# A change to a kernel

A Trainium2 kernel in raw Bass. Each change is traced through the code before it is run; then its result is given, and at the end why.

## The inputs

From the reference program:

~~~python
D_MODEL = 1024
BATCH = 1
SEQ = 256
DEPTH = 1
MEM_LEN = 256
D_MIX = D_MODEL
HEAD_DIM = 64
NSA_HEADS = 8
NSA_KV_GROUPS = 2
NSA_HPG = NSA_HEADS // NSA_KV_GROUPS
CMP_BLOCK = 32
CMP_STRIDE = 16
SLC_BLOCK = 64
SLC_TOPK = 16
WINDOW = 512
Q_BLOCK = 128
RWKV_HEADS = 8
RWKV_DIM = RWKV_HEADS * HEAD_DIM
DECAY_LORA = 64
ICLR_LORA = 64
GATE_LORA = 128
GN_EPS = HEAD_DIM * 1e-5
X_HEADS = 4
X_HEAD_DIM = D_MODEL // X_HEADS
N_EXPERTS = 32
TOP_K = 4
D_EXPERT = D_MODEL
SWIGLU_LIMIT = 7.0
SWIGLU_ALPHA = 1.702
MOE_ROW_BLOCK = 256
RMS_EPS = 1e-6
NEG_INF = -1e30
BIG = 1e9
NSA_SPLITS = (NSA_HEADS * HEAD_DIM,) + (NSA_KV_GROUPS * HEAD_DIM,) * 6 + (NSA_HEADS * 3,)
RWKV_SPLITS = (RWKV_DIM, RWKV_DIM, RWKV_DIM, DECAY_LORA, ICLR_LORA, GATE_LORA)
NSA_PROJ = sum(NSA_SPLITS)
RWKV_PROJ = sum(RWKV_SPLITS)
P_TOTAL = NSA_PROJ + RWKV_PROJ
kernel_name = "nsa_rwkv7_hybrid_moe_block"
~~~

The reference program's inputs, by name, type and shape:

~~~text
x: float32 [1, 256, 1024]
mem: float32 [1, 256, 1024]
norm_mix_g: float32 [1, 1024]
w_in: float32 [1, 1024, 3096]
q_norm_g: float32 [1, 64]
k_cmp_norm_g: float32 [1, 64]
k_slc_norm_g: float32 [1, 64]
k_win_norm_g: float32 [1, 64]
cmp_pe_k: float32 [1, 32, 64]
cmp_pe_v: float32 [1, 32, 64]
cmp_k_w1: float32 [1, 2048, 64]
cmp_k_w2: float32 [1, 64, 64]
cmp_v_w1: float32 [1, 2048, 64]
cmp_v_w2: float32 [1, 64, 64]
rwkv_mu: float32 [1, 1792]
rwkv_w0: float32 [1, 512]
rwkv_w_up: float32 [1, 64, 512]
rwkv_a0: float32 [1, 512]
rwkv_a_up: float32 [1, 64, 512]
rwkv_g_up: float32 [1, 128, 512]
rwkv_k_k: float32 [1, 512]
rwkv_k_a: float32 [1, 512]
rwkv_r_k: float32 [1, 8, 64]
rwkv_ln_w: float32 [1, 512]
rwkv_ln_b: float32 [1, 512]
w_out: float32 [1, 1024, 1024]
norm_x_g: float32 [1, 1024]
norm_mem_g: float32 [1, 1024]
xq_w: float32 [1, 1024, 1024]
xk_w: float32 [1, 1024, 1024]
xv_w: float32 [1, 1024, 1024]
xq_norm_g: float32 [1, 256]
xk_norm_g: float32 [1, 256]
xo_w: float32 [1, 1024, 1024]
norm_ffn_g: float32 [1, 1024]
router_w: float32 [1, 1024, 32]
router_b: float32 [1, 32]
mlp1_w: float32 [1, 32, 1024, 2048]
mlp1_b: float32 [1, 32, 2048]
mlp2_w: float32 [1, 32, 1024, 1024]
mlp2_b: float32 [1, 32, 1024]
~~~

## The kernel

This version passes the check below. Parts that the changes do not touch are left out, as marked.

~~~python
from contextlib import ExitStack
import numpy as np
import concourse.bass as bass
from concourse import mybir
P = 128
F32 = mybir.dt.float32
I32 = mybir.dt.int32
ALU = mybir.AluOpType
ACT = mybir.ActivationFunctionType
AX = mybir.AxisListType.X
T = 256
TT = T // P
# ... lines 13 to 15 left out
HD = 64
# ... lines 17 to 25 left out
ITEMS = NE + EXTRA
# ... lines 27 to 60 left out
VPAD = -(-NV // 16) * 16
# ... lines 62 to 72 left out
def build(nc, a, out):
    ctx = ExitStack()
    with ctx:
        sems = {}
        def sem(name):
            if name not in sems:
                sems[name] = ctx.enter_context(nc.semaphore(name))
            return sems[name]
# ... lines 81 to 95 left out
        before = sb("before", P)
# ... lines 97 to 121 left out
        psum = ctx.enter_context(nc.psum_tensor("ps", [P, 8, 512], F32))
# ... lines 123 to 247 left out
        def _(pe):
# ... lines 249 to 261 left out
            def project(t, w, act, cols=2):
                for g in range(cols):
# ... lines 264 to 280 left out
            def keep_busy(times):
                for _ in range(times):
                    pe.matmul(psum[:, 7, 0:P], ones[:, :], ones[:, :], start=True, stop=True)
# ... lines 284 to 286 left out
            keep_busy(11)
# ... lines 288 to 315 left out
            for name, rows, w, act in (("zw", slice(0, 64), 0, wdad), ("az", slice(64, 128), 0, wdad),
                                       ("gg", slice(0, 128), 1, gd)):
# ... lines 318 to 412 left out
            def parts_step(tt):
                pe.wait_ge(sem("rwkv_ready"), 1)
                for pp in range(2):
                    both = [tile("gm", tt, pp, q, freed=("gm_masked", 4 * tt + 2 * pp + q + 1))
                            for q in range(2)]
                    for n in range(2):
                        p = 2 * pp + n
                        for w, lhs in enumerate((bhT, khT)):
                            for c in range(2):
                                for q in range(2):
                                    r, now = slice(64 * q, 64 * q + 64), slice(64 * c, 64 * c + 64)
# ... lines 424 to 429 left out
            def g3_step():
                both = [tile("g3", q, freed=("parts_masked", q + 1)) for q in range(2)]
                for tt in range(TT):
                    for p in range(4):
                        for c in range(2):
                            for q in range(2):
                                r, now = slice(64 * q, 64 * q + 64), slice(64 * c, 64 * c + 64)
# ... lines 437 to 442 left out
            def inv_step(s):
                name, kind, lhs, rhs, _ = INV[s]
                for q in range(2):
# ... lines 446 to 450 left out
                    for n in range(8):
                        m = 8 * q + n
                        for c in range(2):
                            r = slice(64 * c, 64 * c + 64)
# ... lines 455 to 458 left out
            def qt_step():
# ... lines 460 to 462 left out
                for tt in range(TT):
                    for p in range(4):
                        for q in range(2):
                            for c in range(2):
                                r = slice(64 * c, 64 * c + 64)
# ... lines 468 to 472 left out
            def akv_step():
                pe.wait_ge(sem("tok"), 4)
                pe.wait_ge(sem("p1_made"), 2)
                for q in range(2):
                    t = tile("akv", q, freed=("akv", q + 1))
                    for n in range(8):
                        tt, p = n // 4, n % 4
                        for c in range(2):
                            r = slice(64 * c, 64 * c + 64)
# ... lines 482 to 485 left out
            def z_step():
                pe.wait_ge(sem("inv_added"), 2 * len(ADDS))
                for q in range(2):
                    pe.wait_ge(sem("akv"), q + 1)
                    t = tile("z", q, freed=("z", q + 1))
                    for n in range(8):
                        for c in range(2):
                            r = slice(64 * c, 64 * c + 64)
# ... lines 494 to 496 left out
            def chunk_step(c):
                tt, cc, rows = c // 2, c % 2, slice(64 * (c % 2), 64 * (c % 2) + 64)
                if c > 0:
# ... lines 500 to 502 left out
                    for p in range(4):
                        for q in range(2):
                            r = slice(64 * q, 64 * q + 64)
# ... lines 506 to 509 left out
                if c < 3:
                    pe.wait_ge(sem("tok"), 8)
                    t = tile("ds", c, freed=("state", c + 1))
                    for p in range(4):
                        for q in range(2):
                            cols = slice((2 * p + q) * HD, (2 * p + q + 1) * HD)
# ... lines 516 to 518 left out
                            pe.matmul(o, tokK[rows, tt, cols], tokV[rows, tt, cols], start=True, stop=False)
                            mm = pe.matmul(o, tokB[rows, tt, cols], U[rows, matrix(q, tt, p), :],
                                           start=False, stop=True)
                    mm.then_inc(sem("tile_ready"), 1)
            def y_step(tt):
                pe.wait_ge(sem("u"), 4 * tt + 4)
                both = [tile("y", tt, c, freed=("y", 2 * tt + c + 1)) for c in range(2)]
                for p in range(4):
                    for q in range(2):
                        m, cols = matrix(q, tt, p), slice((2 * p + q) * HD, (2 * p + q + 1) * HD)
                        for c in range(2):
                            r = slice(64 * c, 64 * c + 64)
                            pe.matmul(both[c][64 * q:64 * q + 64, p * CH:(p + 1) * CH], tokV[r, tt, cols],
                                      GM[r, 3, m, :], start=True, stop=False)
                        for c in range(2):
                            r = slice(64 * c, 64 * c + 64)
# ... lines 535 to 539 left out
                for p in range(4):
                    for c in range(2):
                        for q in range(2):
                            r = slice(64 * q, 64 * q + 64)
# ... lines 544 to 584 left out
            def cmpsc_step():
                pe.wait_ge(sem("queries_normed"), 2)
                pe.wait_ge(sem("kcmp"), 1)
                for tt in range(TT):
                    both = [tile("cmpsc", tt, g, freed=("cmp_scores", 2 * tt + g + 1)) for g in range(NSA_G)]
                    for i in range(4):
                        for g in range(NSA_G):
                            r = slice(64 * g, 64 * g + 64)
# ... lines 593 to 596 left out
            def score_step(u):
# ... lines 598 to 603 left out
                for b, keys in enumerate((ksT, kwT)):
                    for g in range(NSA_G):
                        r = slice(64 * g, 64 * g + 64)
# ... lines 607 to 671 left out
            def crossed_sum(last):
                pe.wait_ge(sem("part_squares" if last else "squares_added"), 8)
                if not last:
                    tile("ss", "crossed", freed=("token_rs", 6))
                t = psum[:, tiles["ss", "crossed"][0], :]
                for tt in range(TT):
                    for c in range(2 if last else 1):
                        part = sq[1][:, c] if last else sqs[:, 0]
                        mm = pe.matmul(t[:, NE * tt:NE * tt + NE], part[:, tt * P:(tt + 1) * P], ones[:, 0:NE],
                                       start=not last and tt == 0, stop=last and c == 1, skip_group_check=True)
                if last:
# ... lines 683 to 734 left out
                if n % 2 == 0:
                    pe.wait_ge(sem("vx"), n // 2 + 1)
                t = tile("xo", n, freed=("ox", n + 1))
                for c in range(2):
                    for m in range(2):
                        mm = pe.matmul(t[:, c * P:(c + 1) * P], vxm[:, m, i * X_HD + c * P:i * X_HD + (c + 1) * P],
                                       xpt[:, n % 2, m, :], start=m == 0, stop=m == 1)
                mm.then_inc(sem("tile_ready"), 1)
            for step, n in CROSS:
                {"project": xproject, "norm": xqnorm, "score": xscore, "turn": xturn, "pv": xpv, "xv": xv_step}[step](n)
            pe.wait_ge(sem("ox"), 8)
            logits = psum[:, 7, :]
            def router_step(j):
                pe.wait_ge(sem("h_added"), j + 5)
                for k in (2 * j, 2 * j + 1):
                    r = slice(NE * (k % 4), NE * (k % 4) + NE)
                    mm = pe.matmul(logits[r, 0:T], rw[:, k, :], hT[:, k, :], start=k < 4, stop=k >= 4,
                                   skip_group_check=True)
                if j == 3:
                    mm.then_inc(sem("logits_made"), 1)
            def turn_rows(half):
                pe.wait_ge(sem("h_added"), 2 * half + 6)
                for tt in range(TT):
                    t = tile("rows", tt, half, freed=("h_rows", 2 * half + tt + 1))
                    for k in range(4):
                        mm = pe.transpose(t[:, k * P:(k + 1) * P], hT[:, 4 * half + k, tt * P:(tt + 1) * P], ident[:, :])
                    mm.then_inc(sem("tile_ready"), 1)
            for j in range(4):
                loaded(J_XO[j])
                t = tile("xout", j, freed=("h_added", j + 5))
                project(t, wjob(J_XO[j]), oxT).then_inc(sem("tile_ready"), 1)
                if j >= 1:
                    router_step(j - 1)
            turn_rows(0)
            crossed_sum(False)
            router_step(3)
            crossed_sum(True)
            pe.wait_ge(sem("logits_T"), 1)
            t = tile("logits", freed=("chosen", 1))
            for tt in range(TT):
                mm = pe.matmul(t[:, tt * NE:(tt + 1) * NE], logT[:, tt * P:(tt + 1) * P], ident32[:, :],
# ... lines 776 to 782 stand in the diff
            pe.matmul(t[:, NE:2 * NE], ones[:, :], chosen[:, 0, :], start=False, stop=True, skip_group_check=True) \
              .then_inc(sem("tile_ready"), 1)
            t = tile("counts", freed=("places", 2), bank=6)
            pe.matmul(t[:, 0:NE], ones[:, :], chosen[:, 0, :], start=True, stop=False)
            pe.matmul(t[:, 0:NE], ones[:, :], chosen[:, 1, :], start=False, stop=True) \
              .then_inc(sem("tile_ready"), 1)
            def gather():
                for k in range(KD):
                    for tt in range(TT):
                        mm = pe.matmul(psum[:, 4 + k // 4, k % 4 * PAIR:(k % 4 + 1) * PAIR], h[:, tt, k * P:(k + 1) * P],
                                       sel[:, tt, :], start=tt == 0, stop=tt == 1)
                    if k % 4 == 3:
                        mm.then_inc(sem("gathered"), 1)
            def scatter(par):
                for tt in range(TT):
                    for o2 in range(2):
                        r = slice(64 * o2, 64 * o2 + 64)
                        mm = pe.matmul(psum[:, 2 * tt + o2, :], selgT[par][r, tt, :], yb[r, :],
                                       start=False, stop=False, skip_group_check=True)
                mm.then_inc(sem("scattered"), 1)
            def landed(i, c, stage):
                loads = i + 1 if c or stage == 0 else i + 2
                pe.wait_ge(sem(f"piece_in_{c}"), loads * 16)
            def hidden_bias(g):
                n, half, r = g // 2, g % 2, slice(NE * g, NE * g + NE)
                pe.matmul(psum[64 * half:64 * half + 64, 4 + n, :], hot[r, :], bias1[r, :], start=True, stop=False)
            def hidden(i, par, n, stage, ahead, last):
                for k in range(KD):
                    if stage == 0 and n == 0 and k == 4:
                        pe.wait_ge(sem("slots_in"), 2)
                    at = 8192 * n + 1024 * k
                    c = at // PIECE
                    parts = aheads[ahead] if c == 0 and ahead is not None else (None, None)
                    w = parts[k % 4 // 2]
                    if w is not None:
                        if k == 0:
                            pe.wait_ge(sem(f"ahead_in_{ahead}"), 16 if parts[1] is None else 32)
                        at = at % 2048
                    else:
                        if at % PIECE == 0 or parts[0] is not None and k == 2:
                            landed(i, c, stage)
# ... lines 824 to 828 left out
                    if 1024 * (k + 1) % PIECE == 0:
                        mm.then_inc(sem("piece_used"), 1)
                        if last and par and n and k == 3:
# ... lines 832 to 840 left out
            def second(i, n, sides, stage):
                pe.wait_ge(sem("act_out"), i * 2 + 2 + n)
                for q in sides:
                    for m in range(2):
# ... lines 845 to 847 left out
                        for o2 in range(2):
                            mm = pe.matmul(psum[64 * o2:64 * o2 + 64, 7, :],
                                           actT[:, 2 * n + m, 64 * q:64 * q + 64],
                                           ring[:, at + 512 * o2:at + 512 * o2 + 512],
# ... lines 852 to 854 left out
            def item(j, par, stage, ahead=None, last=False):
# ... lines 856 to 862 left out
                hidden(i, par, 0, stage, ahead, last)
                pe.wait_ge(sem("gated"), i + 1)
                pe.wait_ge(sem("y_out"), i + 1)
                for tt in range(TT):
                    mm = pe.transpose(psum[:, 7, tt * P:(tt + 1) * P], selg[:, tt, :], ident[:, :])
                mm.then_inc(sem("gated_turned"), 1)
                if last and par:
                    scatter(1 - par)
                if first:
                    pe.wait_ge(sem("gate_spread"), 1)
                    for tt in range(TT):
                        mm = pe.transpose(psum[:, 6, tt * P:(tt + 1) * P],
                                          gate4[:, tt, :, :].rearrange("p a b -> p (a b)"), ident[:, :])
                    mm.then_inc(sem("gate_turned"), 1)
                if first:
                    for g in range(2, 4):
                        hidden_bias(g)
                hidden(i, par, 1, stage, ahead, last)
                if first:
                    pe.wait_ge(sem("gate_taken"), 1)
                pe.wait_ge(sem("selgT"), i + 1)
                if last and par:
                    second(i, 0, (0,), stage)
                    turn_act(i, 1)
                    second(i, 0, (1,), stage)
                    second(i, 1, (0,), stage)
                    pe.wait_ge(sem("late_in"), 16)
                    second(i, 1, (1,), stage)
                    return
                turn_act(i, 0)
                if first:
                    for g in range(4):
                        r = slice(NE * g, NE * g + NE)
                        pe.matmul(psum[:, g, :], gateT[r, g // 2, :], bias2[r, :], start=True, stop=False,
                                  skip_group_check=True)
                else:
                    scatter(1 - par)
                turn_act(i, 1)
                if par:
                    pe.wait_ge(sem("selected"), j + 2)
# ... lines 903 to 908 stand in the diff
            pe.wait_ge(sem("bias_in"), 32)
            item(0, 0, 0)
            item(0, 1, 1)
            pe.wait_ge(sem("tabled"), 1)
            last_pair = pe.value_load(tabi[0:1, 0:1], min_val=NE // 2 - 1, max_val=(ITEMS + 1) // 2 - 1)
            with pe.Fori(1, AHEAD_AT // 2) as j:
                for par in range(2):
                    item(j, par, 1)
            for a in range(len(aheads)):
                item((AHEAD_AT + a) // 2, a % 2, 1, ahead=a)
                for bank in range(4) if a == len(aheads) - 1 else ():
                    pe.matmul(psum[:, bank, :], ident[:, :], h[:, bank // 2, bank % 2 * 512:bank % 2 * 512 + 512],
                              start=False, stop=False, skip_group_check=True)
            with pe.Fori((AHEAD_AT + len(aheads)) // 2, last_pair) as j:
                for par in range(2):
                    item(j, par, 1)
            for par in range(2):
                item(last_pair, par, 1, last=True)
            for side in range(2):
                pe.wait_ge(sem("y_out"), last_pair * 2 + 3 + side)
                cols = slice(256 * side, 256 * side + 256)
                for tt in range(TT):
                    for o2 in range(2):
# ... lines 932 to 939 stand in the diff
            return st[:, 48 + 2 * i:50 + 2 * i]
        def xback(i):
            return st[:, 56 + 2 * i:58 + 2 * i]
        def unit_stat(kind, u):
            at = 48 + 8 * kind + 4 * (u % 2)
            return st[:, at:at + 4]
        @block.vector
        def _(dve):
            counts = {}
            def link(ins, name="vector_step"):
                counts[name] = counts.get(name, 0) + 1
                ins.then_inc(sem(name), 1)
                dve.wait_ge(sem(name), counts[name])
            def stt(o, x, s, y, op0, op1):
                return dve.scalar_tensor_tensor(out=o, in0=x, scalar=s, in1=y, op0=op0, op1=op1)
            for c in range(4):
                dve.wait_ge(sem(f"first_in_{c}"), 32 if c < 3 else 16)
                ks = slice(2 * c, 2 * c + 2)
                g = vec("norm_mix_g", 2 * c, 2).unsqueeze(2)
                link(dve.tensor_tensor(xg[:, ks, :], hT[:, ks, :], bcast(g, P, 2, T), ALU.mult), "x_gained")
                dve.wait_ge(sem("norm_squares"), c + 1)
                link(dve.tensor_tensor(xss[:, 2 * c, :], xss[:, 2 * c, :], xss[:, 2 * c + 1, :], ALU.add), "norm_summed")
            dve.wait_ge(sem("rms_ready"), 1)
            for c in range(4):
                ks = slice(2 * c, 2 * c + 2)
                link(dve.tensor_tensor(hnT[:, ks, :], xg[:, ks, :], bcast(xrs.unsqueeze(1), P, 2, T), ALU.mult),
                     "normed")
            link(dve.memset(shifted[:, :, :, 0:1], 0.0))
            b = ready(dve, "job", J_LORA)
            link(dve.tensor_tensor(shifted[:, 0, :, 1:T + 1], view(psum[:, b, :], 0, 2, T),
                                   bcast(xrs.unsqueeze(1), P, 2, T), ALU.mult), "lora_taken")
            link(dve.tensor_scalar(omka[:, :], vec("rwkv_k_a", 0, 4), -1.0, 1.0, ALU.mult, ALU.add))
            dve.wait_ge(sem("norm_squares"), 6)
            link(dve.tensor_tensor(mss[:, 0:4, :], mss[:, 0:4, :], mss[:, 4:8, :], ALU.add))
            link(dve.tensor_tensor(mss[:, 0:2, :], mss[:, 0:2, :], mss[:, 2:4, :], ALU.add))
            link(dve.tensor_tensor(mss[:, 0, :], mss[:, 0, :], mss[:, 1, :], ALU.add), "norm_summed")
            for half in range(2):
                ks = slice(4 * half, 4 * half + 4)
                g = vec("norm_mem_g", 4 * half, 4).unsqueeze(2)
                link(dve.tensor_tensor(memT[:, ks, :], memT[:, ks, :], bcast(g, P, 4, T), ALU.mult))
# ... lines 980 to 995 left out
            for half in range(2):
                ks = slice(4 * half, 4 * half + 4)
# ... lines 998 to 1105 left out
            def chunk_step(c):
                tt, rows = c // 2, slice(64 * (c % 2), 64 * (c % 2) + 64)
                dve.wait_ge(sem("z"), 2)
                for q in range(2):
                    at = slice(8 * q + 4 * tt, 8 * q + 4 * tt + 4)
# ... lines 1111 to 1133 left out
            def yvar_step(tt):
                dve.wait_ge(sem("y_rs"), tt + 1)
                link(dve.tensor_tensor(YC[tt], YC[tt], Y[tt], ALU.mult))
                for p in range(4):
                    c = slice(p * P, (p + 1) * P)
# ... lines 1139 to 1141 left out
                now = slice(tt * P, (tt + 1) * P)
# ... lines 1143 to 1329 left out
            light(0)
            for tt in range(TT):
                ins = dve.tensor_copy(gate4[:, tt, :, :], bcast(gate[:, tt, 0:NE].unsqueeze(1), P, 4, NE))
            ins.then_inc(sem("gate_spread"), 1)
            fill_slots(0)
            def item(j, par, first=False, last=False):
                i = j * 2 + par
                dve.wait_ge(sem("gated_turned"), i + 1)
                for tt in range(TT):
                    ins = dve.tensor_scalar(selg[:, tt, :], iotas[:, :], rank[:, tt, bass.ds(i, 1)],
                                            gate[:, tt, bass.ds(i, 1)], ALU.is_equal, ALU.mult)
                ins.then_inc(sem("gated"), 1)
                if not par and not last:
                    choose(j + 1)
                if first:
                    first_tables()
                for n in range(2):
                    dve.wait_ge(sem("piece_used"), i * PIECES + W1_PIECES * (n + 1))
                    dve.wait_ge(sem("swiglu"), i * 2 + 1 + n)
                    dve.tensor_scalar(gl, psum[:, 4 + n, 0:256], 7.0, None, ALU.min).then_inc(sem("glu"), 1)
                    dve.tensor_scalar(ll, psum[:, 4 + n, 256:512], 7.0, -7.0, ALU.min, ALU.max) \
                       .then_inc(sem("lin"), 1)
                    dve.wait_ge(sem("lin"), i * 2 + n + 1)
                    stt(ll, ll, 1.0, gl, ALU.add, ALU.mult).then_inc(sem("glin"), 1)
                    dve.wait_ge(sem("glin"), i * 2 + n + 1)
                    dve.wait_ge(sem("sig"), i * 2 + n + 1)
                    dve.tensor_tensor(actv[:, n * 256:(n + 1) * 256], ll, sg, ALU.mult) \
                       .then_inc(sem("swiglu"), 1)
                    if n == 0:
                        dve.wait_ge(sem("gated_turned"), i + 2)
                        dve.tensor_copy(selgT[par], view(psum[:, 7, 0:256], 0, TT, P)).then_inc(sem("selgT"), 1)
                light(i + 1)
                if first:
                    second_tables()
                if par and not last:
                    fill_slots(j + 1)
            item(0, 0, first=True)
            item(0, 1)
            last_pair = dve.value_load(tabi[0:1, 0:1], min_val=NE // 2 - 1, max_val=(ITEMS + 1) // 2 - 1)
            with dve.Fori(1, last_pair) as j:
                for par in range(2):
# ... lines 1371 to 1379 stand in the diff
            def link(ins, name="scalar_step"):
                counts[name] = counts.get(name, 0) + 1
                ins.then_inc(sem(name), 1)
                act.wait_ge(sem(name), counts[name])
            def f(o, x, func, **kw):
                return act.activation(o, x, func, **kw)
            def inv_root(dst, src, name, scale=1.0, eps=EPS):
                link(f(dst, src, ACT.Ln, scale=scale, bias=eps_col[:, 0:1] if eps == EPS else eps_col[:, 1:2]))
                link(f(dst, dst, ACT.Exp, scale=-0.5), name)
            def root(dst, src, name):
                link(f(dst, src, ACT.Sqrt, bias=eps_col[:, 0:1]), name)
            LOGEXP, SIGMOID = "natural_log_exp_and_others", "sigmoid_and_others"
            for c in range(4):
                cols = slice(512 * c, 512 * c + 512)
                act.dma_start(wsl[:, cols], a["w_front"][J_LORA, :, cols]) \
                   .then_inc(sem(f"first_in_{c}" if c < 3 else "weights_in_0"), 16)
            act.preload_act_table_set(LOGEXP)
            act.wait_ge(sem("eps_set"), 1)
            for c in range(4):
                ks = slice(2 * c, 2 * c + 2)
                act.wait_ge(sem(f"first_in_{c}"), 32 if c < 3 else 16)
                link(f(xss[:, ks, :], hT[:, ks, :], ACT.Square), "norm_squares")
            b = ready(act, "xss")
            inv_root(xrs[:, :], psum[:, b, 0:T], "rms_ready", scale=1.0 / D)
            act.wait_ge(sem("mem_in"), 48)
            for half in range(2):
                ks = slice(4 * half, 4 * half + 4)
                link(f(mss[:, ks, :], memT[:, ks, :], ACT.Square), "norm_squares")
            def take(j):
                if j >= 2:
                    act.wait_ge(sem("mixed"), j - 1)
                b = ready(act, "job", j)
                link(f(shifted[:, j % 2, :, 1:T + 1], view(psum[:, b, :], 0, 2, T), ACT.Copy), "job_taken")
            act.wait_ge(sem("lora_taken"), 1)
            take(J_K)
            take(J_K + 1)
            b = ready(act, "mss")
            inv_root(mss[:, 1, :], psum[:, b, 0:T], "rms_ready", scale=1.0 / D)
            act.preload_act_table_set(SIGMOID)
            act.wait_ge(sem("mixed"), 1)
# ... lines 1420 to 1423 left out
            for name, dst in (("zw", sig), ("az", aT), ("gg", gT)):
                for i in range(2):
                    b = ready(act, name, i)
                    for p in (2 * i, 2 * i + 1):
                        src = psum[:, b, (p % 2) * T:(p % 2 + 1) * T]
                        if name == "gg":
                            ins = f(dst[:, p, :], src, ACT.Copy)
# ... lines 1431 to 1450 left out
            link(f(kcT[:, :, :], view(psum[:, b, :], 0, 4, P), ACT.Copy), "kc_copied")
            for tt in range(TT):
                b = ready(act, "values", tt)
                link(f(vsw[:, :, tt, :], view(psum[:, b, 0:256], 0, 2, P), ACT.Copy))
                link(f(gates[:, tt, :], psum[:, b, 256:VALUES], ACT.Copy), "values_taken")
            b = ready(act, "keys")
            link(f(kswT[:, :, :], view(psum[:, b, :], 0, 2, T), ACT.Copy), "keys_taken")
            link(f(nsq[:, :, :], kswT[:, :, :], ACT.Square), "nsa_squares")
            def queries_job(n):
                b = ready(act, "q", n)
                part = qT[:, 2 * n:2 * n + 2, :]
                link(f(part, view(psum[:, b, :], 0, 2, T), ACT.Copy), "queries_taken")
# ... lines 1463 to 1473 left out
            def cmpout_step():
# ... lines 1475 to 1482 left out
                link(f(vcmp[0:NCMP, :, :], view(psum[0:NCMP, b, 0:P], 0, NSA_G, HD), ACT.Copy), "vcmp")
                b = ready(act, "kcn")
                inv_root(crs[:, 0:NCMP], psum[:, b, 0:NCMP], "kcmp_rs")
            def tok_step(kind):
                dst = (tokA, tokB, tokK, tokV)[kind]
                for tt in range(TT):
                    b = ready(act, "tok", kind, tt)
                    link(f(dst[:, tt, :], psum[:, b, :], ACT.Copy), "tok")
            def inv_step(s):
# ... lines 1492 to 1494 left out
                for q in range(2):
                    b = ready(act, "inv", s, q)
                    link(f(BUF[dst][:, 8 * q:8 * q + 8, :], view(psum[:, b, :], 0, 8, CH), ACT.Copy), "inv_copied")
            def qt_step():
                for c in range(2):
                    b = ready(act, "qt", c)
                    link(f(QT[:, c, :, :], view(psum[:, b, :], 0, 8, CH), ACT.Copy), "qt")
            def z_step():
                for q in range(2):
                    b = ready(act, "z", q)
                    link(f(Z[:, 8 * q:8 * q + 8, :], view(psum[:, b, :], 0, 8, CH), ACT.Copy), "z")
            def y_step(tt):
                b = ready(act, "ys", tt)
                link(f(Y[tt], psum[:, b, :], ACT.Copy), "y_state")
# ... lines 1509 to 1516 left out
            def xk_step(j):
                b = ready(act, "xk", j)
                part = kxT[:, 2 * j:2 * j + 2, :]
                link(f(part, view(psum[:, b, :], 0, 2, T), ACT.Copy), "kx_taken")
# ... lines 1521 to 1528 left out
            def xv_step(j):
                b = ready(act, "xv", j)
                link(f(vxm[:, :, j * T:(j + 1) * T], view(psum[:, b, :], 0, 2, T), ACT.Copy), "vx")
# ... lines 1532 to 1548 left out
            def turnp_step(u):
# ... lines 1550 to 1554 left out
                link(f(ptc[0:NCMP, u % 2, :, :], view(psum[0:NCMP, b, 0:2 * P], 0, 2, P), ACT.Copy), "ptc")
                for g in range(NSA_G):
                    b = ready(act, "pt", u, g)
                    link(f(PT[:, u % 2, g, 0:n, :], view(psum[:, b, 0:n * P], 0, n, P), ACT.Copy), "pt")
            def pv_step(u):
                tt, j = units[u]
                if j == 3:
                    act.wait_ge(sem("pv_done"), 4 * (tt + 1))
                    link(f(onT[:, :, tt * P:(tt + 1) * P], view(psum[:, 7, :], 0, 4, P), ACT.Copy), "on")
# ... lines 1564 to 1570 left out
            def block_squares(which):
                n = ("mixed", "crossed").index(which)
                for j in range(4):
# ... lines 1574 to 1577 left out
                    if which == "crossed" and j == 3:
                        act.wait_ge(sem("logits_made"), 1)
                        link(f(logT, psum[:, 7, 0:T], ACT.Copy), "logits_T")
# ... lines 1581 to 1589 left out
            for step, n in CROSS:
                tt, i = n % 2, n // 2
                if step == "project":
                    act.wait_ge(sem("qx_taken"), n + 1)
                    if n:
                        ready(act, "xqn", n - 1)
                    link(f(xsq[:, :, :], qxT[:, 2 * n:2 * n + 2, :], ACT.Square), "qx_squared")
                    if n == 0:
                        token_rs("mixed")
                if step == "norm":
                    act.wait_ge(sem("qx_scale"), 2 * n + 1)
                    inv_root(xmean(n), xmean(n), "token_rs", scale=1.0 / X_HD)
                if step == "score":
                    b = ready(act, "xs", n)
                    act.wait_ge(sem("qx_scale"), 2 * i + 2)
                    act.wait_ge(sem("xmax"), n + 1)
                    if n >= 4:
                        ready(act, "xp", n - 4)
                    link(f(xs[:, n % 4, :], psum[:, b, 0:MEM], ACT.Exp, bias=st[:, 88 + n:89 + n],
                           scale=xscale(i)[:, tt:tt + 1], accum_out=st[:, 32 + n:33 + n]), "xscores")
                if step == "turn":
                    b = ready(act, "xp", n)
                    if n >= 2:
                        ready(act, "xo", n - 2)
                    link(f(xpt[:, n % 2, :, :], view(psum[:, b, 0:256], 0, 2, P), ACT.Copy), "xpt")
                if step == "xv":
                    xv_step(n)
                if step == "pv":
                    b = ready(act, "xo", n)
                    link(f(oxT[:, 2 * i:2 * i + 2, tt * P:(tt + 1) * P], view(psum[:, b, 0:256], 0, 2, P),
                           ACT.Copy), "ox")
            block_squares("crossed")
            token_rs("crossed")
            for half in range(2):
                for tt in range(TT):
                    b = ready(act, "rows", tt, half)
                    link(f(h[:, tt, 512 * half:512 * half + 512], psum[:, b, :], ACT.Copy), "h_rows")
            act.wait_ge(sem("logits_shifted"), 1)
            link(f(le, le, ACT.Exp), "logits_exp")
            act.preload_act_table_set(SIGMOID)
            act.sem_inc(sem("act_out"), 1)
            act.sem_inc(sem("y_out"), 1)
# ... lines 1632 to 1644 stand in the diff
            item(0)
            act.wait_ge(sem("tabled"), 1)
            last_item = act.value_load(tabi[0:1, 62:63], min_val=NE - 1, max_val=ITEMS)
# ... lines 1648 to 1656 stand in the diff
            def link(ins, name="pool_step"):
                step[0] += name == "pool_step"
                ins.then_inc(sem(name), 1)
                pool.wait_ge(sem(name), step[0] if name == "pool_step" else 1)
            def keep(o, op, base, pattern, mult, fill=0.0):
                link(pool.affine_select(out=o, in_=o, compare_op=op, fill=fill, base=base, pattern=pattern,
                                        channel_multiplier=mult))
            def within(o, size):
                n = P // size
                keep(o, ALU.is_ge, 0, [[-size, n], [0, size]], 1)
                keep(o, ALU.is_ge, size - 1, [[size, n], [0, size]], -1)
            link(pool.memset(eps_col[:, 0:1], EPS))
            link(pool.memset(eps_col[:, 1:2], GN_EPS))
            link(pool.memset(ones[:, :], 1.0), "eps_set")
            link(pool.memset(ident[:, :], 0.0))
            keep(ident[:, :], ALU.not_equal, 0, [[-1, P]], 1, fill=1.0)
            link(pool.tensor_tensor(identc[:, :], ident[:, 0:CH], ident[:, CH:P], ALU.add))
            link(pool.memset(mreset[:, :], 1.0))
            link(pool.memset(mreset[:, 0:T:CH], 0.0))
            link(pool.memset(blk[:, :], 1.0))
            within(blk[:, :], HD)
            link(pool.memset(blk64[:, :], 1.0 / HD))
            within(blk64[:, :], HD)
            link(pool.memset(o256[:, :], 1.0 / X_HD), "consts")
            link(pool.memset(mfull, 1.0))
            link(pool.iota(dist[:, :], [[1, T]], base=-P, channel_multiplier=-1,
                           allow_small_or_imprecise_dtypes=True))
            keep(dist[:, :], ALU.is_ge, P, [[-1, T]], 1, fill=NEG)
            for tt in range(TT):
                o = distc[:, tt, :]
                link(pool.iota(o, [[STRIDE, 16]], base=CMP - 1 - P * tt, channel_multiplier=-1,
                               allow_small_or_imprecise_dtypes=True))
                keep(o, ALU.is_ge, P * tt - CMP + 1, [[-STRIDE, 16]], 1, fill=NEG)
                link(pool.memset(maskc[:, tt, :], 1.0))
                keep(maskc[:, tt, :], ALU.is_ge, P * tt - CMP + 1, [[-STRIDE, 16]], 1)
            link(pool.iota(iotas[:, :], [[0, 2], [1, SLOTS]], base=1, channel_multiplier=0,
                           allow_small_or_imprecise_dtypes=True))
            link(pool.iota(reve[:, :], [[-1, NE]], base=64, channel_multiplier=0,
                           allow_small_or_imprecise_dtypes=True))
            link(pool.memset(before[:, :], 1.0))
# ... lines 1697 to 1750 left out
        def _(sp):
            def job_in(j):
                if j >= WSLOTS:
                    sp.wait_ge(sem("tile_ready"), last_tile(j - WSLOTS) + 1)
                if j == J_VALUES:
                    sp.dma_start(slot_values, a["w_values"]).then_inc(sem(f"weights_in_{j % WSLOTS}"), 16)
                else:
                    sp.dma_start(slot(j), a["w_front"][j]).then_inc(sem(f"weights_in_{j % WSLOTS}"), 16)
# ... lines 1759 to 1767 left out
            for c in range(4):
                cols = slice(VPAD + 512 * c if c else 0, VPAD + 512 * c + 512)
                sp.dma_start(xv[:, cols], a["x_T"][:, cols]).then_inc(sem(f"first_in_{c}"), 16)
            sp.wait_ge(sem("first_in_0"), 32)
            job_in(1)
            job_in(2)
            sp.dma_start(memT, a["mem_T"]).then_inc(sem("mem_in"), 16)
            sp.dma_start(lora, a["lora"]).then_inc(sem("mem_in"), 16)
            sp.dma_start(smalls[:, :], a["smalls"]).then_inc(sem("mem_in"), 16)
            def piece(e, c, at=None, name=None):
                lo, hi = at or (PIECE * c, PIECE * (c + 1))
                sp.dma_start(ring[:, lo:hi], a["mlp_w"][bass.ds(e, 1), :, lo:hi].rearrange("e p f -> p (e f)")) \
                  .then_inc(sem(name or f"piece_in_{c}"), 16)
            def piece_ahead(n, half):
                last_use = {(0, 0): [("wout", 3), ("xv", 3)], (2, 0): [("xout", 2)], (2, 1): [("xout", 3)],
                            (3, 0): [("xout", 3)]}
                if (n, half) in ((1, 0), (5, 0)):
                    sp.wait_ge(sem("ox"), 8)
                elif (n, half) in last_use:
                    sp.wait_ge(sem("tile_ready"), max(tiles[use][1] for use in last_use[n, half]) + 1)
                lo = 2048 * half
                sp.dma_start(aheads[n][half], a["mlp_w"][AHEAD_AT + n, :, lo:lo + 2048]) \
                  .then_inc(sem(f"ahead_in_{n}"), 16)
            left = list(range(PIECES))
            for j in range(WSLOTS, len(JOBS)):
# ... lines 1793 to 1796 left out
                if j == J_OUT[2]:
                    sp.wait_ge(sem("rwkv_out"), 2)
                if j >= J_OUT[2] and left:
                    piece(0, left.pop(0))
            piece_ahead(0, 0)
            piece_ahead(0, 1)
            piece_ahead(1, 0)
            piece_ahead(1, 1)
            sp.dma_start(bias1, a["mlp_b1"]).then_inc(sem("bias_in"), 16)
            sp.dma_start(bias2, a["mlp_b2"]).then_inc(sem("bias_in"), 16)
            piece_ahead(5, 0)
            for n in (2, 3):
                for half in range(2):
                    piece_ahead(n, half)
            def item(i, e, which=range(PIECES)):
                for c in which:
                    sp.wait_ge(sem("piece_used"), i * PIECES + (c + 1 - PIECES))
                    piece(e, c)
            sp.wait_ge(sem("half_used"), 1)
            piece(1, 0, at=(0, PIECE // 2))
            sp.wait_ge(sem("piece_used"), 1)
            piece(1, 0, at=(PIECE // 2, PIECE))
            item(1, 1, range(1, PIECES))
            with sp.Fori(2, AHEAD_AT) as i:
                item(i, i)
            for i in range(AHEAD_AT, AHEAD_AT + 5):
                item(i, i, range(1, PIECES))
            sp.sem_inc(sem("piece_in_0"), 16 * 5)
            piece(AHEAD_AT + 5, 0, at=(PIECE // 2, PIECE))
            item(AHEAD_AT + 5, AHEAD_AT + 5, range(1, PIECES))
            with sp.Fori(AHEAD_AT + 6, NE - 2) as i:
                item(i, i)
            sp.wait_ge(sem("tabled"), 1)
            last_item = sp.value_load(tabi[0:1, 62:63], min_val=NE - 1, max_val=ITEMS)
            with sp.Fori(NE - 2, last_item) as i:
                e = sp.value_load(tabi[0:1, bass.ds(i + 1, 1)], min_val=0, max_val=NE - 1)
                item(i, e)
            e = sp.value_load(tabi[0:1, bass.ds(last_item + 1, 1)], min_val=0, max_val=NE - 1)
            before_last = sp.value_load(tabi[0:1, 61:62], min_val=NE - 2, max_val=ITEMS - 1)
            for c in range(PIECES - 1):
                sp.wait_ge(sem("piece_used"), before_last * PIECES + (c + 1))
                piece(e, c)
            sp.wait_ge(sem("piece_used"), before_last * PIECES + PIECES)
            piece(e, PIECES - 1, at=(24576 - 4096, 24576 - 2048))
# ... lines 1841 to 1847 stand in the diff
_INS = ["x_T", "mem_T", "smalls", "lora", "w_front", "w_values", "mlp_w", "mlp_b1", "mlp_b2"]
def laid_out(inputs):
    w = np.empty((NE, P, 24576), np.float32)
    w1 = inputs["mlp1_w"][0].reshape(NE, KD, P, 2, 2, 256, 2)
    w[:, :, 0:16384].reshape(NE, P, 2, KD, 2, 2, 256)[...] = w1.transpose(0, 2, 3, 1, 4, 6, 5)
    w2 = inputs["mlp2_w"][0].reshape(NE, 2, 2, 2, P, D)
    w[:, :, 16384:].reshape(NE, P, 2, 2, 2, D)[...] = w2.transpose(0, 4, 1, 2, 3, 5)
    b1 = inputs["mlp1_b"][0].reshape(NE, 2, 2, 256, 2).transpose(1, 2, 0, 4, 3).reshape(P, 512)
    b2 = inputs["mlp2_b"][0].reshape(NE, 2, 512).transpose(1, 0, 2).reshape(64, 512)
    tiled = {name: np.ascontiguousarray(inputs[name][0].reshape(T, KD, P).transpose(2, 1, 0)) for name in ("x", "mem")}
    columns = {name: inputs[name][0].reshape(-1, P).T if rows > 1 or inputs[name][0].size == P
               else np.concatenate([inputs[name][0].reshape(HD, 1)] * 2) for name, rows in VROWS}
    pe = [inputs[name][0].reshape(CMP // 2, P).T for name in ("cmp_pe_k", "cmp_pe_v")]
    cw2 = np.concatenate([inputs["cmp_k_w2"][0], inputs["cmp_v_w2"][0]])
    rw = inputs["router_w"][0].reshape(KD, P, NE).transpose(1, 0, 2).reshape(P, KD * NE)
    rb = np.broadcast_to(inputs["router_b"][0][None, :], (P, NE))
    smalls = np.concatenate([*pe, cw2, rw, rb], axis=1)
    vectors = np.concatenate([*[columns[name] for name, _ in VROWS], np.zeros((P, VPAD - NV), np.float32)], axis=1)
    lora = np.stack([np.concatenate([inputs["rwkv_w_up"][0], inputs["rwkv_a_up"][0]]), inputs["rwkv_g_up"][0]], axis=1)
    w_in = inputs["w_in"][0].reshape(KD, P, -1).transpose(1, 0, 2)
    heads = w_in[:, :, C_Q:C_Q + 512].reshape(P, KD, NSA_G, 2, 2, HD)
    out_nsa = inputs["w_out"][0, 0:512].reshape(NSA_G, 4, HD, D).transpose(0, 2, 1, 3).reshape(P, 4, D)
    out_rwkv = inputs["w_out"][0, 512:].reshape(4, P, D).transpose(1, 0, 2)
    w_out = np.concatenate([out_nsa, out_rwkv], axis=1)
    front = np.empty((len(JOBS), P, 2048), np.float32)
    for j, (name, c) in enumerate(JOBS):
        if name == "w_in":
            w_j = w_in[:, :, c:c + 256]
        elif name == "values":
            w_values = np.concatenate([w_in[:, :, c0:c0 + n] for c0, n in ((C_VS, P), (C_VW, P), (C_GL, 24))], axis=2)
            w_j = w_values[:, :, 0:256]
        elif name == "keys":
            w_j = np.concatenate([w_in[:, :, C_KS:C_KS + P], w_in[:, :, C_KW:C_KW + P]], axis=2)
        elif name == "q":
            w_j = heads[:, :, :, c].transpose(0, 1, 3, 2, 4)
        elif name == "cmp":
            w_j = np.stack([inputs[n][0].reshape(CMP // 2, P, HD).transpose(1, 0, 2) for n in ("cmp_k_w1", "cmp_v_w1")], axis=1)
        elif name == "w_out":
            w_j = w_out[:, :, c:c + 256]
        else:
            w_j = inputs[name][0].reshape(KD, P, D).transpose(1, 0, 2)[:, :, c:c + 256]
# ... lines 1889 to 1907 left out
~~~

## The check

Each version is built for the chip and then run in the instruction-level simulator with its race detector on. The run must end, and the outputs must be finite and agree with the reference within bounds. A version can fail by a data race, a semaphore race, a deadlock, NaN or inf, wrong values, a read of memory that it has not written, or a refusal by the build. The simulator fills memory that was never written with NaN and refuses most reads of bytes that still belong to an earlier tile.

## Change 1, to the kernel above

~~~diff
--- before.py
+++ after.py
@@ -776,7 +776,7 @@
                                start=True, stop=True)
             mm.then_inc(sem("tile_ready"), 1)
             turn_rows(1)
-            keep_busy(5)
+            keep_busy(6)
             pe.wait_ge(sem("chosen"), 1)
             t = tile("places", freed=("places", 1))
             pe.matmul(t[:, 0:2 * NE], before[:, :], chosen[:, :, :], start=True, stop=False, skip_group_check=True)
@@ -903,6 +903,7 @@
                     gather()
                 for n in range(2):
                     second(i, n, (0, 1), stage)
+            keep_busy(4)
             pe.wait_ge(sem("selected"), 1)
             pe.wait_ge(sem("h_rows"), 4)
             gather()
@@ -932,8 +933,7 @@
                         r = slice(64 * o2, 64 * o2 + 64)
                         mm = pe.matmul(psum[:, 2 * tt + o2, cols], selgT[1][r, tt, :], yb[r, cols],
                                        start=False, stop=False, skip_group_check=True)
-                        if side:
-                            mm.then_inc(sem("scattered"), 1)
+                        mm.then_inc(sem("scattered"), 1)
         def xmean(i):
             return st[:, 64 + 2 * i:66 + 2 * i]
         def xscale(i):
@@ -1371,9 +1371,11 @@
                     item(j, par)
             for par in range(2):
                 item(last_pair, par, last=True)
-            for tt in range(TT):
-                dve.wait_ge(sem("scattered"), last_pair * 2 + 2 + 2 * tt)
-                dve.tensor_copy(h[:, tt, 0:512], psum[:, 2 * tt, :]).then_inc(sem("out_left"), 1)
+            for side in range(2):
+                cols = slice(256 * side, 256 * side + 256)
+                for tt in range(TT):
+                    dve.wait_ge(sem("scattered"), last_pair * 2 + 2 + 4 * side + 2 * tt)
+                    dve.tensor_copy(h[:, tt, cols], psum[:, 2 * tt, cols]).then_inc(sem("out_left"), 1)
         @block.scalar
         def _(act):
             counts = {}
@@ -1632,13 +1634,21 @@
             act.wait_ge(sem("gate_turned"), 1)
             f(gateT, view(psum[:, 6, 0:256], 0, TT, P), ACT.Copy).then_inc(sem("gate_taken"), 1)
             def item(i, last=False):
-                for n in range(2):
+                def gate_half(n):
                     act.wait_ge(sem("glu"), i * 2 + n + 1)
                     f(sg, gl, ACT.Sigmoid, scale=1.702).then_inc(sem("sig"), 1)
-                for n in range(2):
+                def take_turned(n):
                     act.wait_ge(sem("act_turned"), i * 2 + n + 1)
                     f(actT[:, 2 * n:2 * n + 2, :], view(psum[:, 6, n * 256:(n + 1) * 256], 0, 2, P),
                       ACT.Copy).then_inc(sem("act_out"), 1)
+                gate_half(0)
+                if last:
+                    take_turned(0)
+                    gate_half(1)
+                else:
+                    gate_half(1)
+                    take_turned(0)
+                take_turned(1)
                 act.wait_ge(sem("piece_used"), i * PIECES + PIECES)
                 for cols in ((slice(0, 256), slice(256, 512)) if last else (slice(0, 512),)):
                     f(yb[:, cols], psum[:, 7, cols], ACT.Copy).then_inc(sem("y_out"), 1)
@@ -1648,9 +1658,11 @@
             with act.Fori(1, last_item) as i:
                 item(i)
             item(last_item, last=True)
-            for tt in range(TT):
-                act.wait_ge(sem("scattered"), last_item + 2 + 2 * tt)
-                f(h[:, tt, 512:1024], psum[:, 2 * tt + 1, :], ACT.Copy).then_inc(sem("out_right"), 1)
+            for side in range(2):
+                for tt in range(TT):
+                    act.wait_ge(sem("scattered"), last_item + 2 + 4 * side + 2 * tt)
+                    f(h[:, tt, 512 + 256 * side:768 + 256 * side], psum[:, 2 * tt + 1, 256 * side:256 * side + 256],
+                      ACT.Copy).then_inc(sem("out_right"), 1)
         @block.gpsimd
         def _(pool):
             step = [0]
@@ -1841,7 +1853,7 @@
             piece(e, PIECES - 1, at=(24576 - 2048, 24576), name="late_in")
             for tt in range(TT):
                 for o2 in range(2):
-                    sp.wait_ge(sem(("out_left", "out_right")[o2]), tt + 1)
+                    sp.wait_ge(sem(("out_left", "out_right")[o2]), tt + 3)
                     cols = slice(512 * o2, 512 * o2 + 512)
                     sp.dma_start(out[0, tt * P:(tt + 1) * P, cols], h[:, tt, cols]).then_inc(sem("out_done"), 16)
             sp.wait_ge(sem("out_done"), 64)
~~~

### Trace

1. The hunks in order.
 - PE, after `turn_rows(1)`: `keep_busy(5)` becomes 6; bank 7, columns 0:128.
 - PE, before `pe.wait_ge(sem("selected"), 1)`: a new `keep_busy(4)`; bank 7, columns 0:128.
 - PE, final scatter: `then_inc(sem("scattered"), 1)` on every matmul, not only for side 1; banks 0 to 3.
 - DVE tail: the copy of banks 0 and 2 into `h` is split into two column sides; waits on `scattered`, increments of `out_left`.
 - ACT `item`: split into `gate_half` and `take_turned`; for the last item the order is gate 0, turned 0, gate 1, turned 1. Touches `sg`, `gl`, `actT`, bank 6, `sig`, `act_out`.
 - ACT tail: banks 1 and 3 in two sides; `scattered`, `out_right`.
 - SP tail: waits of `tt + 1` become `tt + 3`.

2. The sixth `keep_busy` matmul. Could ACT still be reading bank 7? The router logits are copied by `f(logT, psum[:, 7, 0:T], ACT.Copy), "logits_T"`, and PE passes `pe.wait_ge(sem("logits_T"), 1)` earlier in its own stream. The operands `ones` are the same as in the other five. Closed by that wait.

3. The new `keep_busy(4)`. It writes bank 7 with `start=True, stop=True`. Is anything live there? Since the logits, apart from the `keep_busy` of step 2, the printed PE users of bank 7 are the first item's `pe.transpose(psum[:, 7, ...` and then `second`, both later on PE. The `counts` tile is given bank 6. The `places` tile gets a bank from `tile`, whose body is left out. A tile in bank 7 would have collided with `logits` or with the earlier `keep_busy`, which writes bank 7 while row tiles await ACT, but `places` itself is allocated after that. The printed lines address bank 7 by hand from the `pv` steps on, so nothing printed puts `places` there. The cleared bits in bank 7 matter to no open group: item 0 starts with transposes. No finding.

4. Count of `scattered`. Let lp be `last_pair`. Item 0 runs no scatter (`if first`). Items 1 to 2·lp each run `scatter(1 - par)` once, and the last item runs it under `if last and par`. The base is B = 2·lp + 1. With lp = 15, B = 31.
 The final loop now gives: side 0, (tt0,o0) 32, (tt0,o1) 33, (tt1,o0) 34, (tt1,o1) 35; side 1: 36, 37, 38, 39.

5. DVE waits: `last_pair * 2 + 2 + 4 * side + 2 * tt`: 32, 34, 36, 38. These are exactly the matmuls on banks 0, 2, 0, 2. ACT waits with `last_item` = 31: `last_item + 2 + 4 * side + 2 * tt`: 33, 35, 37, 39, the matmuls on banks 1, 3, 1, 3. The Trainium skill, in "TensorE: Matmul & The Clock Gate", states that matmuls start and complete in program order, so each count names its matmul and all earlier scatters into that bank. The maximum is reached; no hang. A middle trip in the item loops is untouched, because the extra increments come after all of them.

6. Does the old relation hold too? Before, only side 1 gave increments 32 to 35 and the waits were 32, 34 (DVE) and 33, 35 (ACT). This confirms both B and `last_item` = 2·lp + 1.

7. Bank sharing in the tail. DVE reads `psum[:, 0, 0:256]` after count 32. PE's side 1 later writes `psum[:, 0, 256:512]` after only `pe.wait_ge(sem("y_out"), last_pair * 2 + 3 + side)`. Do these overlap in bytes? No: the columns are disjoint. Are they ordered? No semaphore orders the DVE read before the PE write. The Trainium skill's "PSUM — Partial Sum Buffer" says two engines on one bank and quadrant at once collide even at disjoint columns. So this is a real exposure, for banks 0 to 3, if the accesses meet in time.

8. Timing of that exposure. Side 0 issues banks 0, 1, 2, 3 and then side 1 repeats them. Between the end of bank b's side 0 matmul and the start of its side 1 matmul stand three other 256-column matmuls. Run one after another at one column per cycle these would take about 3·107 = 320 ns warm, less where the two row tiles run concurrently, and more if fp32 needs several passes, which the Trainium skill does not say. A DVE copy of 256 fp32 columns from PSUM costs 120 + 256 cycles at 0.96 GHz, about 390 ns. An ACT copy costs 172 + 256 cycles at 1.2 GHz, about 357 ns. The margin therefore depends on the fp32 matmul rate: narrow at a single pass, wide if several passes are taken. It is a possible conflict, not a certain one. Byte-wise there is no race.

9. Is such sharing seen elsewhere? In a non-last item, PE runs `turn_act(i, 0)`, `scatter`, `turn_act(i, 1)`, while ACT reads `psum[:, 6, 0:256]` in between. The body of `turn_act` is left out, so whether it waits for `act_out` there is not decided. That gives no closure either way.

10. ACT's new order in the last item. Could `take_turned(0)` before `gate_half(1)` close a cycle? It waits for `act_turned` 2i+1, from PE's turn of half 0. That turn must stand before `second(i, 0, (0,))`, since `second` waits for `act_out` 2i+2, which only `take_turned(0)` supplies. Its own position is left out. It needs the activations of half 0, hence `swiglu` for n = 0, hence `sig` 2i+1 from `gate_half(0)`, already issued. The DVE wait for `gated_turned` i+2 comes after that `swiglu` increment, and `selgT` follows in the n = 0 branch, before n = 1. `turn_act(i, 1)` needs it, and so does PE's wait for `selgT` before `second(i, 0, (0,))`; both come later. No cycle.

11. Reuse of `sg` and `gl`. `gate_half(1)` writes `sg` after `glu` 2i+2. DVE gives that only after `dve.wait_ge(sem("swiglu"), i * 2 + 1 + n)` with n = 1, which is 2i+2, the end of the last read of `sg` for n = 0. `gl` is rewritten after the same wait, and the `swiglu` chain includes the wait for `sig`. Closed.

12. `actT` and `act_out`. The writes go to halves 0 then 1 with one increment each, as before. The previous item's `second` reads precede the turn on PE, and matmuls complete in order. In the last item PE's `turn_act(i, 1)` follows `second(i, 0, (0,))`, which waits for the half 0 copy, so even bank 6 is ordered there.

13. `h` written earlier. Are its PE readers done? `gather` and the `ident`·`h` matmuls precede the final scatter on PE, and count 32 implies their completion. DVE writes columns 0:512, ACT 512:1024: `512 + 256 * side:768 + 256 * side` gives 512:768 and 768:1024. The fp32 PSUM reads into SBUF are legal for both engines.

14. SP. `out_left` reaches 1 (side 0, tt0), 2 (side 0, tt1), 3 (side 1, tt0), 4 (side 1, tt1). The waits are 3 and 4, so `h[:, 0, 0:512]` and `h[:, 1, 0:512]` are complete. `out_right` is the same. ACT and DVE are strict FIFO, and each semaphore has one incrementing engine. The final 64 is still four DMAs.

15. Weighing. All counts and orders close. The riskiest new access is DVE's or ACT's side 0 read of a bank that PE writes again for side 1. Bytes are disjoint and three matmuls stand between, but no semaphore orders them. If a conflict is reported, it is a bank conflict there. The forecast is a pass, with that as the main reservation.

Verdict before the run: it passes the check (chance of passing: 77 in 100).

### Result

The version failed with a data race.

~~~text
PsumBankConflict: PSUM bank conflict (core 0): DVE READ(ps) and the earlier PE WRITE(ps) both use PSUM bank 0, partitions 0-31, and nothing orders them: the earlier instruction is PE instruction #4033 and engine DVE is only synchronized with PE instructions through #4029.
Prior Instruction I-3659 :  PE Matmult wait:S[y_out]>=R[PE_tmp_3656] out=[dt.float32@ps_set+256:[[4096, 128], [1, 256]]] in=[dt.float32@sb_early_set+2048:[[3648, 64], [1, 256]], dt.float32@sb_early_set+1536:[[3648, 64], [1, 128]]] start_tensor_calc=False stop_tensor_calc=False tile_size=(64, 128) tile_position=(0, 0)  update:S[scattered]++1
Current Instruction I-4900 : DVE TensorCopy wait:S[scattered]>=R[DVE_tmp_4823] out=[dt.float32@sb_hnT_set:[[2048, 128], [1, 256]]] in=[dt.float32@ps_set:[[4096, 128], [1, 256]]]  update:S[out_left]++1
~~~

## Trying a fix

Step 7 found this: #4033, writing `ps+256` in bank 0, is the side 1 matmul, while DVE's read of columns 0:256 is synchronised only through #4029. Each side 1 matmul must wait for the side 0 copy of its bank, on `out_left` or `out_right`.

~~~diff
--- before.py
+++ after.py
@@ -932,4 +932,6 @@
                     for o2 in range(2):
                         r = slice(64 * o2, 64 * o2 + 64)
+                        if side:
+                            pe.wait_ge(sem(("out_left", "out_right")[o2]), tt + 1)
                         mm = pe.matmul(psum[:, 2 * tt + o2, cols], selgT[1][r, tt, :], yb[r, cols],
                                        start=False, stop=False, skip_group_check=True)
~~~

For side 1, PE writes banks 0 and 2 only after `out_left` 1 and 2, and banks 1 and 3 only after `out_right` 1 and 2. The side 0 copies need only `scattered` 32 to 35, given before those waits, so no cycle arises. Copies keep their two sides and all totals stay unchanged. The new risk is another reader of the two semaphores, or a fault later in the tail; both look small. Chance of passing: 91 in 100.

The patched version passed the check.

The run confirms that the added waits on `out_left` and `out_right` cure the fault: the check passes, with the copies still in two sides; the patched version was not run on a chip. Given up is the overlap of a side 1 matmul with the side 0 copy of its own bank; copies of other banks may still overlap it. The change's other hunks passed together with this patch.

## Why change 1 failed

The deciding rule is in the page quoted in step 7: two engines that use one bank and quadrant must be kept apart, whatever the columns. Before change 1 the `if side:` protected these lines: in the final loop `scattered` rose only after the last write to a bank, so each read followed both of its writes.

The chip does not arbitrate: an overlap raises `PSUM_COLLISION` and mostly corrupts the read. Whether the two accesses would overlap in time on a chip was not measured.

The trace in hindsight. Step 7 found the exact pair and wrote "No semaphore orders the DVE read before the PE write", and step 15 still forecast a pass. Step 8 went wrong: it made the verdict a matter of timing, though the check asks for an order. Its own figures also gave no margin: a copy of about 390 ns is longer than a gap of about 320 ns at one pass. Step 8 also left out the `y_out` wait for side 1, which may delay the write but does not order it after the read. "Byte-wise there is no race" is true of the bytes but settles nothing under the page quoted in step 7.

Step 15's "All counts and orders close" contradicts step 7. Step 6 should have asked why the old increments stood under `if side:`. The ACT reads of banks 1 and 3 have the same gap; the patched version closes it for both engines. Step 3 ended with "No finding" without establishing the bank of `places`.

To carry over. When a PSUM evacuation is split by columns so that a read starts before the bank's last matmul, look for a semaphore that orders the read against the later writes to that bank and quadrant. Disjoint columns and estimated durations do not replace one.
